# A change to a kernel

A Trainium2 kernel in raw Bass for eight cores. Each change is traced through the code before it is run; then its result is given, and at the end why.

## The inputs

From the reference program:

~~~python
D_MODEL = 2048
BATCH = 1
SEQ = 512
DEPTH = 1
N_HEADS_A = 8
HEAD_DIM_A = 128
D_A = N_HEADS_A * HEAD_DIM_A
MOBA_BLOCK = 256
MOBA_TOPK = 3
Q_CHUNK = 32
N_BUCKETS = 32
MAX_DISTANCE = 128
N_HEADS_B = 8
QK_DIM_B = 128
V_DIM_B = 128
D_B_QK = N_HEADS_B * QK_DIM_B
D_B = N_HEADS_B * V_DIM_B
RET_CHUNK = 128
ROT_BASE = 10000.0
D_PLE = 256
EPS = 1e-6
SPLIT_SIZES = (D_A, D_A, D_A, D_A, D_B_QK, D_B_QK, D_B, D_B, D_MODEL, D_MODEL)
D_IN = sum(SPLIT_SIZES)
kernel_name = 'hybrid_moba_retention_gated_block'
_drawn_inputs = setup_inputs
def setup_inputs(seed: int = 0) -> dict:
    key = jax.random.key(seed)
    ks = jax.random.split(key, 13)
    f32 = jnp.float32
    nrm = lambda k, shape, s: jax.random.normal(k, shape, f32) * s
    return {
        'x': nrm(ks[0], (BATCH, SEQ, D_MODEL), 1.0),
        'p': nrm(ks[1], (DEPTH, BATCH, SEQ, D_PLE), 1.0),
        'g_mix': 1.0 + nrm(ks[2], (DEPTH, D_MODEL), 0.02),
        'w_in': nrm(ks[3], (DEPTH, D_MODEL, D_IN), D_MODEL ** -0.5),
        'w_a': nrm(ks[4], (DEPTH, D_A, D_MODEL), D_A ** -0.5),
        'w_b': nrm(ks[5], (DEPTH, D_B, D_MODEL), D_B ** -0.5),
        'w_out': nrm(ks[6], (DEPTH, D_MODEL, D_MODEL), D_MODEL ** -0.5),
        'g_ple': 1.0 + nrm(ks[7], (DEPTH, D_MODEL), 0.02),
        'w_ple_gate': nrm(ks[8], (DEPTH, D_MODEL, D_MODEL), D_MODEL ** -0.5),
        'w_ple_proj': nrm(ks[9], (DEPTH, D_PLE, D_MODEL), D_PLE ** -0.5),
        'rel_bias': nrm(ks[10], (N_BUCKETS, N_HEADS_A), 0.5),
        'g_final': 1.0 + nrm(ks[11], (D_MODEL,), 0.02),
    }
def setup_inputs(seed=0):
    import zlib
    import numpy as np
    out = dict(_drawn_inputs(seed))
    spreads = {}
    factors = {'g_mix': 4.705, 'g_ple': 8.0, 'rel_bias': 3.112, 'g_final': 2.905}
    for name, (base, spread) in spreads.items():
        noise = np.random.default_rng([zlib.crc32(name.encode()), seed]).standard_normal(out[name].shape)
        drawn = base * np.exp(spread * noise) if base else spread * noise
        out[name] = __import__('jax').numpy.asarray(drawn.astype(out[name].dtype))
    for name, factor in factors.items():
        out[name] = (out[name] * factor).astype(out[name].dtype)
    return out
~~~

## The kernel

This version passes the check below. Parts that the changes do not touch are left out, as marked.

~~~python
from contextlib import ExitStack
import numpy as np
import concourse.bass as bass
from concourse import mybir
CORES = 8
P = 128
S, D = 512, 2048
NH, DH = 8, 128
D_A = NH * DH
D_PLE = 256
EPS = 1e-6
BUCKETS, MAX_DISTANCE = 32, 128
BLOCK = 256
ROT_BASE = 10000.0
MASK = -1.0e30
BIG = 1.0e38
KT = D // P
TT = S // P
OWN = S // CORES
PER = OWN // TT
CH = 512
STEP = 2 * CH
PAIRS = NH // 2
CHUNKS = KT // 2
REV = S + PER
WIDTH = [(TT - kt) * P for kt in range(TT)]
SEEN = [sum(WIDTH[:kt]) for kt in range(TT + 1)]
F32, F32R = mybir.dt.float32, mybir.dt.float32r
ACT = mybir.ActivationFunctionType
ALU = mybir.AluOpType
AX = mybir.AxisListType
COPY = ACT.Copy
SCALE = float(DH) ** -0.5
UNITS = [("q_b", "h", KT), ("q_a", "h", KT), ("z_b", "h", KT), ("z_a", "h", KT), ("g_b0", "h", KT), ("g_b1", "h", KT),
         ("g_a0", "h", KT), ("g_a1", "h", KT), ("ple0", "p", 2), ("ple1", "p", 2), ("b0", "y_b", NH), ("b1", "y_b", NH),
         ("a0", "y_a", NH), ("a1", "y_a", NH), ("out0", "m", KT), ("out1", "m", KT), ("gate0", "x1", KT),
         ("gate1", "x1", KT)]
UNIT = {name: i for i, (name, *_) in enumerate(UNITS)}
ACC = {"q_b": 4, "q_a": 5, "z_b": 4, "z_a": 5, "g_b0": 4, "g_b1": 4, "g_a0": 4, "g_a1": 4, "ple0": 4, "ple1": 4, "b0": 4,
       "b1": 5, "a0": 0, "a1": 2, "out0": 4, "out1": 5, "gate0": 0, "gate1": 3}
TURN_BANK, SCORE_BANK, FOLD_BANK, MEAN_BANK = 6, 7, 5, 2
Y_BANK = 7, 1
RING = 9
HIS = 3
CTX_RING = 3
X_SLOTS, EXTRA_SLOTS = 16, 4
LONG = {"own": 0.87, "keys": 5.45, "fold": 0.87, "fold_turn": 0.45, "scores_a": 3.5, "ctx": 1.75, "val": 0.87,
        "unit_turn": 0.45, "scores_b": 0.87, "turn_p": 0.45, "turn_a": 0.4, "x_rms": 1.7, "y_turn": 0.45}
BLOCK_LONG = 1.52
BLOCKS = "own", "keys", "fold", "val", "xT", "xn"
LEAD = 4.0
SPLIT_AHEAD = 4
class Plan:
    def __init__(self):
        self.entries, self.due = [], []
        self.pe, self.dma, self.s = 9.0, 3.0, 0
        self.own = []
        self.hold = False
    def emit(self, kind, *rest):
        if kind in BLOCKS:
            self.entries.append((kind, self.s) + rest)
            self.s += 1
            self.dma += BLOCK_LONG
        else:
            self.entries.append((kind,) + rest)
        self.pe += LONG.get(kind, 0.0)
    def flush(self, everything=False):
        while self.due and (everything or self.due[0][0] <= self.pe):
            self.emit(*self.due.pop(0)[1])
    def job(self, delay, *entry):
        self.due.append((self.pe + delay, entry))
        self.due.sort(key=lambda d: d[0])
    def step(self, kind, *rest):
        self.emit(kind, *rest)
        self.hold = False
        self.flush()
    def split(self, *block):
        at, passed = len(self.entries), 0
        while at and self.entries[at - 1][0] not in ("keys", "x_square", "split") and passed < SPLIT_AHEAD:
            at -= 1
            passed += self.entries[at][0] in BLOCKS
        self.entries.insert(at, ("split",) + block)
    def want(self, *names):
        for name in names:
            self.own += [(UNIT[name], k) for k in range(UNITS[UNIT[name]][2])]
    def own_step(self):
        u, k = self.own.pop(0)
        self.emit("own", u, k)
        self.flush()
        name, _, steps = UNITS[u]
        if k == steps - 1:
            self.hold = True
            self.job(0.1, "unit_out", u)
            if name[:2] == "q_" or name[0] == "a" or name[:3] == "out":
                self.job(1.4, "unit_turn", u)
                self.job(2.0, "unit_in", u)
            if name[:4] == "gate":
                self.job(1.0, "unit_in", u)
    def fill(self, most=99, least=0):
        n = 0
        while self.own and n < most and (n < least or (not self.hold and self.dma + BLOCK_LONG <= self.pe - LEAD)):
            self.own_step()
            n += 1
def make_plan():
    plan = Plan()
    step, job, fill = plan.step, plan.job, plan.fill
    plan.emit("load", "gains")
    plan.want("q_b", "q_a", "z_b", "z_a", "g_b0", "g_b1", "g_a0", "g_a1", "ple0", "ple1")
    for k in range(CHUNKS):
        plan.split("xT", k)
        plan.split("keys", 0, k)
        plan.emit("xT", k)
        step("keys", 0, k)
        plan.emit("x_square", k)
        if k == 0:
            for name in ("x_f", "eyes", "x_tok"):
                plan.emit("load", name)
            plan.dma += 3.0
            job(0.0, "own_scale")
            job(3.0, "own_rms")
        if k == 3:
            plan.emit("load", "bias")
            plan.emit("load", "turn")
            plan.dma += 2.0
            job(0.0, "bias_row")
        if k == 5:
            plan.emit("load", "decay")
            plan.dma += 3.0
        if k:
            fill()
    job(3.0, "x_rms")
    for j in range(4):
        job(0.0, "k_turn", 0, j)
        job(2.0 + 0.1 * j, "k_sum", 0, j)
    fill(least=6)
    plan.flush()
    for k in range(CHUNKS):
        plan.split("keys", 1, k)
        step("keys", 1, k)
        if k == 1:
            for i in range(2):
                at = 7.0 * i + 4.0
                for delay, name in ((0.0, "scores_b"), (1.2, "decay"), (2.4, "turn_b"), (3.4, "p_b")):
                    job(at + delay, name, i)
        if k == 5:
            plan.emit("load", "bias_table")
        fill()
    for j in range(4):
        job(0.0, "k_turn", 1, j)
        job(2.0 + 0.1 * j, "k_sum", 1, j)
    for i in range(2):
        at = 7.0 * i + 10.0
        for delay, name in ((0.0, "scores_b"), (1.2, "decay"), (2.4, "turn_b"), (3.4, "p_b")):
            job(at + delay, name, 2 + i)
    def context(n):
        step("ctx", n)
        plan.emit("ctx_out", n)
    def turn(c, g):
        plan.emit("fold_turn", c, g)
        plan.emit("fold_in", c, g)
    def fold(c, g):
        step("fold", c, g)
        plan.emit("fold_out", c, g)
    values = []
    def value():
        if values:
            step("val", values.pop(0))
    def scores(c):
        plan.emit("xn", c)
        step("scores_a", c)
        plan.emit("split", "xn", c)
    d = 0
    for c in range(CHUNKS):
        fold(c, 0)
        fill(most=1, least=1)
        value()
        fill(least=1)
        fold(c, 1)
        fill(most=2)
        value()
        fill(least=0 if c else 1)
        turn(c, 0)
        if c >= 4:
            context(d)
            values.append(d)
        if c:
            scores(c - 1)
        else:
            fill(least=1)
        turn(c, 1)
        if c >= 4:
            context(d + 1)
            values.append(d + 1)
            d += 2
    fill(most=1, least=1)
    value()
    fill(least=1)
    value()
    context(d)
    values.append(d)
    scores(CHUNKS - 1)
    for b in range(TT):
        at = 3.2 * b
        for delay, name in ((0.0, "soft"), (2.6, "exp"), (3.4, "norm"), (5.4, "turn_a"), (6.2, "p_a")):
            job(at + delay, name, b)
    context(d + 1)
    values.append(d + 1)
    d += 2
    for d in range(d, 2 * KT, 2):
        fill(most=1, least=1)
        value()
        fill(least=1)
        value()
        if d == KT:
            job(0.3, "y_out", 0)
            job(3.0, "y_turn", 0)
            job(3.6, "y_in", 0)
            plan.flush(everything=True)
        if d == KT + 4:
            plan.want("b0", "b1")
            plan.emit("load", "g_rows")
        fill()
        context(d)
        context(d + 1)
        values += [d, d + 1]
    fill(most=1, least=1)
    value()
    fill(most=1, least=1)
    value()
    job(0.3, "y_out", 1)
    job(1.4, "y_turn", 1)
    job(2.0, "y_in", 1)
    while plan.own:
        plan.own_step()
    plan.flush(everything=True)
    plan.want("a0", "a1")
    while plan.own:
        plan.own_step()
    for name in ("out", "gate"):
        pair = UNIT[name + "0"], UNIT[name + "1"]
        plan.own = [(u, k) for half in range(2) for u in pair for k in range(half * KT // 2, (half + 1) * KT // 2)]
        if name == "gate":
            job(2.5, "x1_rms")
        while plan.own:
            plan.own_step()
    plan.flush(everything=True)
    plan.emit("finish")
    return plan.entries
PLAN = make_plan()
STREAM = [e for e in PLAN if e[0] in BLOCKS]
WEIGHTS = [e for e in STREAM if e[0] not in ("xT", "xn")]
W_OF = {(e[0],) + e[2:]: w for w, e in enumerate(WEIGHTS)}
S_OF = {(e[0],) + e[2:]: e[1] for e in STREAM}
SPLIT_OF = {e[1:]: n for n, e in enumerate(e for e in PLAN if e[0] == "split")}
RING_SLOT = X_SLOTS
HI_SLOT = RING_SLOT + RING
EXTRA_SLOT = HI_SLOT + HIS
SLOTS = EXTRA_SLOT + EXTRA_SLOTS
def share_slots():
    lands, highs = {}, {}
    free = [(RING_SLOT + i, None) for i in range(RING)]
    high = [(HI_SLOT + i, None) for i in range(HIS)]
    queue = list(range(len(STREAM)))
    def give():
        while free and queue:
            lands[queue.pop(0)] = free.pop(0)
    splits_left = 2 * CHUNKS
    for e in PLAN:
        give()
        if e[0] == "split" and S_OF[e[1:]] not in lands:
            raise ValueError(f"{e} comes before a slot for its block")
        if e[0] == "split" and e[1] == "keys":
            highs[S_OF[e[1:]]] = high.pop(0)
            splits_left -= 1
        if e[0] in ("own", "fold", "val", "keys"):
            former = "step", W_OF[(e[0],) + e[2:]]
            free.append((lands[e[1]][0], former))
            if e[0] == "keys":
                (high if len(high) < splits_left else free).append((highs[e[1]][0], former))
        elif e[0] == "split" and e[1] in ("xT", "xn"):
            free.append((lands[S_OF[e[1:]]][0], (e[1], e[2])))
        elif e[0] == "scores_a" and e[1] == CHUNKS - 1:
            free += [(EXTRA_SLOT + i, ("scores_a", e[1])) for i in range(EXTRA_SLOTS)]
        elif e[0] == "ctx" and e[1] >= KT and e[1] % 2:
            i = (e[1] - KT) // 2
            free += [(i, ("ctx", e[1])), (CHUNKS + i, ("ctx", e[1]))]
    give()
    return lands, highs
LANDS, HIGHS = share_slots()
def own_positions(core):
    i, tile = np.arange(OWN) // TT, np.arange(OWN) % TT
    return P * (TT - 1 - tile) + PER * core + PER - 1 - i
def shape_constants(core):
    f = np.float32
    pos = own_positions(core)
    dist = int(pos[0]) - np.arange(REV)
    n = np.maximum(dist, 0)
    exact = BUCKETS // 2
    large = exact + (np.log(np.maximum(n, 1).astype(f) / f(exact)) / f(np.log(MAX_DISTANCE / exact))
                     * f(BUCKETS - exact)).astype(np.int32)
    bucket = np.where(n < exact, n, np.minimum(large, BUCKETS - 1))
    onehot = ((np.arange(BUCKETS)[:, None] == bucket[None]) & (dist >= 0)[None]).astype(f)
    mask = np.broadcast_to(np.where(dist >= 0, f(0), f(MASK)), (NH, REV)).astype(f)
    theta = (f(1) / (f(ROT_BASE) ** np.linspace(0, 1, DH // 2, dtype=f))).astype(f)
    ang = (np.arange(S, dtype=f)[:, None] * theta[None]).astype(f).T
    cos, sin = np.cos(ang).astype(f), np.sin(ang).astype(f)
    cos, sin = np.concatenate([cos, cos]), np.concatenate([-sin, sin])
    gamma = 1.0 - 2.0 ** (-5.0 - np.arange(NH))
    diff = pos[:, None] - np.arange(S)[None, :]
    decay = np.where(diff >= 0, gamma[:, None, None] ** np.maximum(diff, 0), 0.0).astype(f)
    decay = decay.reshape(PAIRS, P, S).transpose(1, 0, 2)
    eye, own = np.eye(P, dtype=f), np.eye(OWN, dtype=f)
    turn = np.stack([cos, sin], axis=1)
    eyes = np.concatenate([eye, np.tile(own, (2, 2))], axis=1)
    return {"c_onehot": onehot, "c_mask": mask, "c_turn": turn, "c_turn_own": np.ascontiguousarray(turn[:, :, pos]),
            "c_decay": np.ascontiguousarray(decay), "c_eyes": eyes}
def hybrid_block(nc, w_stream, x_t, x_n, x_f, x_tok, p_own, gains, g_final, rel_bias, c_onehot, c_mask, c_turn, c_turn_own,
                 c_decay, c_eyes, out):
    bias_row = nc.dram_tensor("bias_row", [NH, REV], F32)
    top = [(nc.sbuf_base + 31) // 32 * 32]
    def place(name, shape, dt=F32):
        offset = top[0]
        top[0] += (4 * int(np.prod(shape[1:])) + 31) // 32 * 32
        assert top[0] <= nc.sbuf_usable_end, (name, top[0], nc.sbuf_usable_end)
        return nc.alloc_sbuf_tensor_at(name, shape, dt, offset=offset), offset
    def overlay(base, size):
        used = [0]
        def put(name, shape, dt=F32):
            offset = base + used[0]
            used[0] += 4 * int(np.prod(shape[1:]))
            assert used[0] <= size, (name, used[0], size)
            return nc.alloc_sbuf_tensor_at(name, shape, dt, offset=offset)
        return put
    KIB = 1024
# ... lines 335 to 342 left out
    over_slots, over_raw = overlay(x_at, 4 * STEP * SLOTS), overlay(x_at, 4 * STEP * SLOTS)
    slots = [over_slots(f"slot{i}", [P, STEP], F32R) for i in range(SLOTS)]
    raw = [over_raw(f"raw{i}", [P, STEP]) for i in range(SLOTS)]
    k_rot, k_at = place("k_rot", [P, 4, S])
# ... lines 347 to 413 left out
    with ExitStack() as ctx:
        bank = [ctx.enter_context(nc.psum_tensor(f"bank{i}", [P, CH], F32)) for i in range(8)]
        key_banks, turn_bank, score_bank, fold_bank = bank[0:4], bank[TURN_BANK], bank[SCORE_BANK], bank[FOLD_BANK]
        moba = bank[0][:, :], bank[1][:, 0:WIDTH[1]], bank[2][:, 0:WIDTH[2]], bank[1][:, WIDTH[1]:CH]
        def sem(name):
            return ctx.enter_context(nc.semaphore(name))
        raw_landed = {slot: sem(f"raw_landed{slot}") for slot in sorted({slot for slot, _ in LANDS.values()})}
        gains_landed, own_landed, row_landed = sem("gains_landed"), sem("own_landed"), sem("row_landed")
        eyes_landed, bias_in_landed, turn_landed = sem("eyes_landed"), sem("bias_in_landed"), sem("turn_landed")
# ... lines 423 to 439 left out
        fold_out_done, fold_turned, qk_hi_ready, qk_lo_ready = (sem("fold_out_done"), sem("fold_turned"), sem("qk_hi_ready"),
                                                                sem("qk_lo_ready"))
        scores_a_done, scaled, gate_summed = sem("scores_a_done"), sem("scaled"), sem("gate_summed")
        gate_finite, cap_ready, biased, max_ready = sem("gate_finite"), sem("cap_ready"), sem("biased"), sem("max_ready")
        exp_done, row_inv_ready, probs_a_ready, p_a_turned = (sem("exp_done"), sem("row_inv_ready"), sem("probs_a_ready"),
                                                              sem("p_a_turned"))
        pA_hi_ready, pA_lo_ready = sem("pA_hi_ready"), sem("pA_lo_ready")
        ctx_done, ctx_ready = sem("ctx_done"), sem("ctx_ready")
        y_squared, y_root, y_inv_ready = sem("y_squared"), sem("y_root"), sem("y_inv_ready")
        y_gated, y_normed, y_turned, y_ready = sem("y_gated"), sem("y_normed"), sem("y_turned"), sem("y_ready")
        b_gated, a_gated, merged_ready, m_ready = sem("b_gated"), sem("a_gated"), sem("merged_ready"), sem("m_ready")
        x1_ready, x1_squared, x1_f_ready = sem("x1_ready"), sem("x1_squared"), sem("x1_f_ready")
        x1_summed, x1_root, inv1_ready, inv1_half_ready = (sem("x1_summed"), sem("x1_root"), sem("inv1_ready"),
                                                           sem("inv1_half_ready"))
        gate_tanh, gate_added, x2_ready, x2_squared, x2_scaled = (sem("gate_tanh"), sem("gate_added"), sem("x2_ready"),
                                                                  sem("x2_squared"), sem("x2_scaled"))
        x2_summed, x2_root, inv2_ready, result_ready = sem("x2_summed"), sem("x2_root"), sem("inv2_ready"), sem("result_ready")
        out_stored = sem("out_stored")
        block = ctx.enter_context(nc.Block())
        def blocks(tile):
            return tile.rearrange("p (b t) -> p b t", t=OWN)
        def tiles(row):
            return row.rearrange("p (j c) -> p j c", c=P)
        def per_token(row):
            return row.unsqueeze(1).broadcast_to([P, NH, OWN])
        def raw_of(s):
            return raw[LANDS[s][0]][:, :]
        def landing(s):
            slot = LANDS[s][0]
            return raw_landed[slot], 16 * sum(LANDS[t][0] == slot for t in range(s + 1))
        def raw_wait(eng, s):
            semaphore, value = landing(s)
            eng.wait_ge(semaphore, value)
        def acc_of(unit):
            return bank[ACC[UNITS[unit][0]]]
        emptied = {"q_b": (nat_ready, 1), "q_a": (nat_ready, 2), "z_b": (z_ready, 1), "z_a": (z_ready, 2),
                   "g_b0": (g_ready, 1), "g_b1": (g_ready, 2), "g_a0": (g_ready, 3), "g_a1": (g_ready, 4),
                   "ple0": (ple_ready, 1), "ple1": (ple_ready, 2), "b0": (b_gated, 1), "b1": (b_gated, 2),
                   "a0": (a_gated, 1), "a1": (a_gated, 2), "out0": (x1_ready, 1), "out1": (x1_ready, 2)}
        def unit_done(eng, unit):
            eng.wait_ge(step_done, W_OF["own", unit, UNITS[unit][2] - 1] + 1)
        def context_bank(n):
            return bank[3 if n % 2 == 0 or n < KT // 2 else FOLD_BANK if n < KT else 0]
        turn_units = [e[1] for e in PLAN if e[0] == "unit_turn"]
        def parts_of(kind, *rest):
            if kind == "xT":
                k = rest[0]
                return [t[:, 2 * k:2 * k + 2, :].rearrange("p k n -> p (k n)") for t in (xT_hi, xT_lo)]
            if kind == "xn":
                k = rest[0]
                return [t[:, 2 * k:2 * k + 2, :, :].rearrange("p k t n -> p (k t n)") for t in (xn_hi, xn_lo)]
            s = S_OF[(kind,) + rest]
            return slots[HIGHS[s][0]][:, :], slots[LANDS[s][0]][:, :]
        def pB_part(weights, kt, pair):
            n = TT - kt
            part = weights[:, SEEN[kt]:SEEN[kt] + n * P].rearrange("p (b h t) -> p h b t", b=n, h=NH)
            return part[:, 2 * pair:2 * pair + 2, :, :]
        def turned_pair(kt):
            n = TT - kt
            part = score_bank[:, kt * P:(kt + 1) * P].rearrange("p (h t b) -> p h b t", h=2, b=TT)
            return part[:, :, 0:n, :]
        turned_fold = turn_bank[:, :].rearrange("p (f n b) -> p f b n", f=2, b=TT)
        def by_block(folded, c, g):
            half = CH // TT // 2
            return folded[:, c % 2, :, :].rearrange("p f (b n) -> p f b n", b=TT)[:, :, :, g * half:(g + 1) * half]
        def pA_part(weights, kt, b):
            return weights[:, SEEN[kt] + b * P:SEEN[kt] + (b + 1) * P]
        @block.sync
        def _(sp):
            def slot_empty(former):
                if former is None:
                    return
                kind, i = former
                if kind == "step":
                    sp.wait_ge(step_done, i + 1)
                elif kind == "scores_a":
                    sp.wait_ge(scores_a_done, i + 1)
                elif kind == "ctx":
                    sp.wait_ge(ctx_done, i + 1)
                else:
                    sp.wait_ge(lo_ready, SPLIT_OF[kind, i] + 1)
                    if kind == "xT":
                        sp.wait_ge(x_squared, i + 1)
            w = 0
            for e in PLAN:
                kind = e[0]
                if kind in BLOCKS:
                    s = e[1]
                    slot_empty(LANDS[s][1])
                    if kind == "xT":
                        src = x_t[e[2]]
                    elif kind == "xn":
                        src = x_n[e[2]]
                    else:
                        src = w_stream[w]
                        w += 1
                    semaphore, _ = landing(s)
                    sp.dma_start(raw_of(s), src).then_inc(semaphore, 16)
                elif kind == "load":
                    what = e[1]
                    if what == "gains":
                        sp.dma_start(g_cols[:, :, :], gains).then_inc(gains_landed, 16)
                    elif what == "x_f":
                        sp.dma_start(h[:, :, :], x_f).then_inc(own_landed, 16)
                    elif what == "eyes":
                        sp.dma_start(eyes[:, :], c_eyes).then_inc(eyes_landed, 16)
                    elif what == "x_tok":
                        sp.dma_start(x_row[:, :, :], x_tok).then_inc(row_landed, 16)
                    elif what == "bias":
                        sp.dma_start(rel_sb[:, :], rel_bias).then_inc(bias_in_landed, 16)
                        sp.dma_start(onehot[:, :], c_onehot).then_inc(bias_in_landed, 16)
                        sp.dma_start(mask_row[:, :], c_mask).then_inc(bias_in_landed, 16)
                        sp.dma_start(p_sb[:, :, :], p_own).then_inc(p_landed, 16)
                    elif what == "turn":
# ... lines 554 to 573 left out
        def _(pool):
            pool.wait_ge(inv_x_ready, 1)
            pool.wait_ge(decay_landed, 16)
            for pair in range(PAIRS):
                for i in range(2):
                    if i:
                        pool.wait_ge(decay_scaled, 2 * pair + 1)
                    pool.tensor_tensor(decay[:, pair, :], decay[:, pair, :], inv_x[:, :], ALU.mult
                                       ).then_inc(decay_scaled, 1)
        @block.tensor
        def _(pe):
            def passes(acc, st_hi, st_lo, mv_hi, mv_lo, first, last):
                pe.matmul(acc, st_hi, mv_hi, start=first, stop=False)
                pe.matmul(acc, st_hi, mv_lo, start=False, stop=False)
                return pe.matmul(acc, st_lo, mv_hi, start=False, stop=last)
            def split_ready(*what):
                pe.wait_ge(hi_ready, SPLIT_OF[what] + 1)
                pe.wait_ge(lo_ready, SPLIT_OF[what] + 1)
            def halves(acc, st, left, right, first, last):
                pe.matmul(acc[0:OWN, :], st, left, start=first, stop=last)
                return pe.matmul(acc[OWN:P, :], st, right, start=first, stop=last)
            def key_bank_empty(n):
                pe.wait_ge(k_cos, n + 1)
                pe.wait_ge(k_swapped, 2 * (n + 1))
            def own_step(s, u, k):
                name, operand, steps = UNITS[u]
                if k == 0:
                    former = [other for other, *_ in UNITS[:u] if ACC[other] == ACC[name]]
                    if former:
                        pe.wait_ge(*emptied[former[-1]])
                    elif name == "q_a":
                        pe.wait_ge(bias_added, 2)
                    if name == "b1":
                        pe.wait_ge(ctx_ready, KT)
                    if name in ("a0", "gate1"):
                        pe.wait_ge(ctx_ready, 2 * KT)
                    if name == "a1":
                        pe.wait_ge(pA_lo_ready, TT)
                    if operand == "h":
                        pe.wait_ge(h_ready, 1)
                    elif operand == "p":
                        pe.wait_ge(p_landed, 16)
                    elif operand in ("y_a", "y_b"):
                        pe.wait_ge(y_ready, 1 if operand == "y_b" else 2)
                if operand == "m" and k in (0, KT // 2):
                    pe.wait_ge(m_ready, 1 if k == 0 else 2)
                if operand == "x1" and k in (0, KT // 2):
                    pe.wait_ge(x1_f_ready, 1 if k == 0 else 2)
                raw_wait(pe, s)
                st = {"h": h, "p": p_sb, "y_a": y_a, "y_b": y_b, "m": m_f, "x1": x1_f}[operand]
                halves(acc_of(u), st[:, k, :], raw_of(s)[:, 0:CH], raw_of(s)[:, CH:], k == 0, k == steps - 1
                       ).then_inc(step_done, 1)
            def keys_step(half, k):
                split_ready("xT", k)
                split_ready("keys", half, k)
                hi, lo = parts_of("keys", half, k)
                for kk in range(2):
                    for j in range(4):
                        if k == 0 and kk == 0 and half:
                            key_bank_empty(j)
                        cols = slice(kk * CH + j * DH, kk * CH + (j + 1) * DH)
                        mm = passes(key_banks[j][:, :], hi[:, cols], lo[:, cols],
                                    xT_hi[:, 2 * k + kk, :], xT_lo[:, 2 * k + kk, :],
                                    k == 0 and kk == 0, k == CHUNKS - 1 and kk == 1)
                mm.then_inc(step_done, 1)
            def fold_step(s, c, g):
# ... lines 640 to 653 left out
            def scores_a_step(c):
                pe.wait_ge(qk_lo_ready, 2 * (c + 1))
                if c == 0:
                    key_bank_empty(7)
                for f in range(2):
                    ft = 2 * c + f
                    hi, lo = tiles(qk_hi[:, c % 2, f, :]), tiles(qk_lo[:, c % 2, f, :])
                    for b in range(TT):
                        w = WIDTH[b]
                        mm = passes(moba[b], hi[:, b, :], lo[:, b, :], xT_hi[:, ft, 0:w], xT_lo[:, ft, 0:w],
                                    ft == 0 and b < 3, ft == KT - 1 and b != 1)
                mm.then_inc(scores_a_done, 1)
            def ctx_bank(n):
                return context_bank(n)
            def ctx_step(n):
                br, d = divmod(n, KT)
                if d == 0:
                    if br == 0:
                        pe.wait_ge(pB_lo_ready, PAIRS)
                    else:
                        pe.wait_ge(pA_lo_ready, TT)
                if br == 0 and d % 2 == 0:
                    split_ready("xn", d // 2)
                if ctx_bank(n) is fold_bank:
                    pe.wait_ge(fold_out_done, 2 * CHUNKS)
# ... lines 679 to 687 left out
            def val_step(s, n):
                br, d = divmod(n, KT)
                pe.wait_ge(ctx_ready, n + 1)
                if d == 0:
                    if br == 0:
                        pe.wait_ge(pB_lo_ready, PAIRS)
                    else:
                        pe.wait_ge(pA_lo_ready, TT)
                raw_wait(pe, s)
                acc = bank[Y_BANK[br]]
                for i in range(PAIRS):
                    for w in range(2):
                        head = 2 * i + w
                        mm = pe.matmul(acc[w * OWN:(w + 1) * OWN, i * P:(i + 1) * P], ctx_sb[:, n % CTX_RING, head * OWN:(head + 1) * OWN],
                                       raw_of(s)[:, head * DH:(head + 1) * DH], start=d == 0 and i == 0,
                                       stop=d == KT - 1 and i == PAIRS - 1)
                mm.then_inc(step_done, 1)
            def turn_row(row):
                for j in range(4):
                    mm = pe.transpose(turn_bank[:, j * P:(j + 1) * P], row[:, j * P:(j + 1) * P], ident)
                return mm
            pe.wait_ge(consts_set, 2)
            for e in PLAN:
                kind = e[0]
                if kind == "own":
                    own_step(*e[1:])
                elif kind == "keys":
                    keys_step(*e[2:])
                elif kind == "fold":
                    fold_step(*e[1:])
                elif kind == "val":
                    val_step(*e[1:])
                elif kind == "scores_a":
                    scores_a_step(e[1])
                elif kind == "ctx":
                    ctx_step(e[1])
                elif kind == "own_rms":
                    pe.wait_ge(own_squared, 1)
                    pe.wait_ge(eyes_landed, 16)
                    pe.matmul(turn_bank[:, 0:1], join, own_ss[:, :], start=True, stop=True).then_inc(own_summed, 1)
                elif kind == "bias_row":
                    pe.wait_ge(bias_in_landed, 48)
                    for i in range(2):
                        part = slice(i * REV // 2, (i + 1) * REV // 2)
                        acc = (score_bank, bank[ACC["q_a"]])[i]
                        pe.matmul(acc[0:NH, 0:REV // 2], rel_sb[:, :], onehot[:, part], start=True, stop=True
                                  ).then_inc(bias_mm, 1)
                elif kind == "x_rms":
                    pe.wait_ge(x_summed, CHUNKS - 1)
                    pe.wait_ge(bias_added, 1)
# ... lines 738 to 740 left out
                    mm.then_inc(x_mean_done, 1)
                elif kind == "scores_b":
                    pair = e[1]
                    pe.wait_ge(q_rotated, 1)
# ... lines 745 to 749 left out
                    for w in range(2):
                        mm = pe.matmul(score_bank[w * OWN:(w + 1) * OWN, :], q_b[:, 2 * pair + w, :],
                                       k_rot[:, (2 * pair + w) % 4, :], start=True, stop=True)
                    mm.then_inc(scores_b_done, 1)
                elif kind == "turn_b":
                    pe.wait_ge(probs_b_ready, e[1] + 1)
                    for kt in range(TT):
                        mm = pe.transpose(score_bank[:, kt * P:(kt + 1) * P], probs[:, kt * P:(kt + 1) * P], ident)
                    mm.then_inc(p_b_turned, 1)
                elif kind == "fold_turn":
                    n = 2 * e[1] + e[2]
                    pe.wait_ge(fold_out_done, n + 1)
                    if n:
                        pe.wait_ge(qk_lo_ready, n)
                    else:
                        pe.wait_ge(q_a_ready, 1)
                        pe.wait_ge(q_rotated, 1)
                    for f in range(2):
                        for i in range(2):
                            to, of = (2 * f + i) * P, (2 * i + f) * P
                            mm = pe.transpose(turn_bank[:, to:to + P], nat[:, n % 2, of:of + P], ident)
                    mm.then_inc(fold_turned, 1)
                elif kind == "turn_a":
                    b = e[1]
                    pe.wait_ge(probs_a_ready, b + 1)
                    for kt in range(TT - b):
                        mm = pe.transpose(moba[b][:, kt * P:(kt + 1) * P], probs_a[:, SEEN[b] + kt * P:SEEN[b] + (kt + 1) * P],
                                          ident)
                    mm.then_inc(p_a_turned, 1)
                elif kind == "y_turn":
                    br = e[1]
                    if br == 0:
                        pe.wait_ge(qk_lo_ready, 2 * CHUNKS)
                        pe.wait_ge(y_normed, 1)
                    else:
                        pe.wait_ge(y_ready, 1)
                        pe.wait_ge(y_gated, 2)
                    turn_row(y_row).then_inc(y_turned, 1)
                elif kind == "unit_turn":
                    u = e[1]
                    name = UNITS[u][0]
                    n = turn_units.index(u)
                    if name in ("q_b", "q_a"):
                        pe.wait_ge(nat_ready, n + 1)
# ... lines 794 to 830 left out
        def _(act):
            act.wait_ge(consts_set, 2)
            act.activation(root_warm[:, :], eps_col[:, :], ACT.Square)
            for e in PLAN:
                kind = e[0]
                if kind == "split":
# ... lines 837 to 839 left out
                    raw_wait(act, s)
                    if what[0] == "xT":
                        i = what[1]
                        act.wait_ge(gains_landed, 16)
# ... lines 844 to 847 left out
                    else:
                        if what[0] == "xn":
                            act.wait_ge(scores_a_done, what[1] + 1)
                        elif HIGHS[s][1] is not None:
                            act.wait_ge(step_done, HIGHS[s][1][1] + 1)
                        act.activation(hi, raw_of(s), COPY).then_inc(hi_ready, 1)
                elif kind == "x_square":
                    i = e[1]
                    if i >= 3:
                        act.wait_ge(x_summed, i - 2)
                    raw_wait(act, S_OF["xT", i])
                    act.activation(x_sq[:, 1 + i % 2 if i else 0, :], raw_of(S_OF["xT", i]), ACT.Square).then_inc(x_squared, 1)
                elif kind == "own_scale":
                    act.wait_ge(row_landed, 16)
# ... lines 862 to 866 left out
                elif kind == "bias_row":
                    act.wait_ge(bias_added, 2)
                    act.dma_start(bias_row[:, :], bias_vec[:, :]).then_inc(bias_stored, 16)
                elif kind == "x_rms":
                    act.wait_ge(x_mean_done, 1)
                    act.activation(inv_x[:, :], score_bank[:, :], ACT.Sqrt, bias=eps_col[:, :], scale=1.0 / D
                                   ).then_inc(x_root, 1)
                elif kind == "unit_out":
# ... lines 875 to 898 left out
                    elif name[:4] == "gate":
# ... lines 900 to 903 left out
                        if i:
                            act.activation(root_warm[:, :], eps_col[:, :], ACT.Sqrt)
                elif kind == "unit_in":
                    u = e[1]
                    name = UNITS[u][0]
                    if name in ("q_b", "q_a"):
# ... lines 910 to 912 left out
                        else:
                            act.wait_ge(q_cos, 1)
                            for to, at in ((0, 64), (64, 0)):
                                act.activation(q_swap[to:to + 64, :, :], blocks(turn_bank[at:at + 64, :]), COPY
                                               ).then_inc(q_swapped, 1)
                    elif name in ("a0", "a1"):
# ... lines 919 to 926 left out
                elif kind == "k_turn":
# ... lines 928 to 931 left out
                    act.wait_ge(k_cos, n + 1)
                    for to, at in ((0, 64), (64, 0)):
                        act.activation(k_swap[to:to + 64, j, :], key_banks[j][at:at + 64, :], COPY).then_inc(k_swapped, 1)
                elif kind == "p_b":
                    pair = e[1]
# ... lines 937 to 942 left out
                elif kind == "fold_out":
                    n = 2 * e[1] + e[2]
                    act.wait_ge(step_done, W_OF[("fold",) + e[1:]] + 1)
                    if n >= 2:
                        act.wait_ge(fold_turned, n - 1)
                    act.activation(nat[:, n % 2, :], fold_bank[:, :], COPY).then_inc(fold_out_done, 1)
                elif kind == "fold_in":
# ... lines 950 to 954 left out
                    act.activation(by_block(qk_hi, c, g), turned_fold, COPY).then_inc(qk_hi_ready, 1)
                elif kind == "exp":
                    b = e[1]
                    act.wait_ge(max_ready, b + 1)
                    part = probs_a[:, SEEN[b]:SEEN[b + 1]]
                    act.activation(part, part, ACT.Exp, bias=neg_max[:, b:b + 1], accum_out=row_sum[:, b:b + 1]
                                   ).then_inc(exp_done, 1)
                elif kind == "p_a":
                    b = e[1]
                    act.wait_ge(p_a_turned, b + 1)
# ... lines 965 to 967 left out
                elif kind == "ctx_out":
                    n = e[1]
                    act.wait_ge(ctx_done, n + 1)
                    if n >= CTX_RING:
                        act.wait_ge(step_done, W_OF["val", n - CTX_RING] + 1)
                    acc = context_bank(n)
                    act.activation(ctx_sb[:, n % CTX_RING, :].rearrange("p (n b) -> p n b", b=TT),
                                   acc[:, :].rearrange("p (b n) -> p n b", b=TT), COPY, scale=gmix_col[:, n % KT:n % KT + 1]
                                   ).then_inc(ctx_ready, 1)
                elif kind == "y_out":
                    if e[1] == 0:
                        act.wait_ge(step_done, W_OF["val", KT - 1] + 1)
                        act.wait_ge(probs_a_ready, TT)
                        act.wait_ge(p_a_turned, TT)
# ... lines 982 to 1001 left out
        def _(dve):
            dve.memset(eps_col[:, :], EPS).then_inc(consts_set, 1)
            dve.memset(ones[:, :], 1.0).then_inc(consts_set, 1)
            for e in PLAN:
# ... lines 1006 to 1115 left out
                elif kind == "k_turn":
                    half, j = e[1:]
                    dve.wait_ge(step_done, W_OF["keys", half, CHUNKS - 1] + 1)
                    dve.wait_ge(turn_landed, 32)
                    if half:
# ... lines 1121 to 1150 left out
                elif kind == "soft":
# ... lines 1152 to 1154 left out
                    if b == 0:
                        dve.wait_ge(scores_a_done, CHUNKS)
                        dve.wait_ge(table_landed, 16 * NH)
                        dve.wait_ge(probs_b_ready, PAIRS)
                    dve.tensor_tensor(part, moba[b], inv_x[:, 0:w], ALU.mult).then_inc(scaled, 1)
                    dve.wait_ge(scaled, b + 1)
                    if b < 2:
                        dve.tensor_reduce(gate_sum[:, :], part[:, 0:BLOCK], AX.X, ALU.add).then_inc(gate_summed, 1)
# ... lines 1163 to 1172 left out
                    else:
                        dve.tensor_tensor(part, part, rel, ALU.add).then_inc(biased, 1)
                        dve.wait_ge(biased, b + 3)
                    dve.tensor_reduce(neg_max[:, b:b + 1], part, AX.X, ALU.max, negate=True).then_inc(max_ready, 1)
                elif kind == "norm":
                    b = e[1]
# ... lines 1179 to 1184 left out
                elif kind == "p_a":
                    b = e[1]
                    dve.wait_ge(pA_hi_ready, b + 1)
                    for kt in range(TT - b):
                        done = dve.tensor_tensor(pA_part(pA_lo, kt, b), moba[b][:, kt * P:(kt + 1) * P],
                                                 pA_part(pA_hi, kt, b).bitcast(F32), ALU.subtract)
                    done.then_inc(pA_lo_ready, 1)
                elif kind == "y_out":
                    br = e[1]
                    dve.wait_ge(step_done, W_OF["val", br * KT + KT - 1] + 1)
                    dve.wait_ge(z_ready, 2)
                    dve.wait_ge(y_turned if br else y_squared, 1)
# ... lines 1197 to 1218 left out
def own_columns(w):
    return w.reshape(P, 4, 2, P).transpose(0, 2, 1, 3).reshape(P, STEP)
def stream_blocks(w_in, w_a, w_b, w_out, w_pg, w_pp):
    at = {name: i * D_A for i, name in enumerate(["q_a", "k_a", "v_a", "z_a", "q_b", "k_b", "v_b", "z_b"])}
# ... lines 1223 to 1252 left out
def to_rows(x):
    return np.ascontiguousarray(x.reshape(OWN, 2, 4, 2, P).transpose(3, 0, 1, 2, 4).reshape(P, 2, CH))
def unpack(rows):
    return rows.reshape(2, OWN, 2, 4, P).transpose(1, 2, 3, 0, 4).reshape(OWN, D)
def kernel(**inputs):
# ... lines 1258 to 1282 left out
    args = {name: nc.dram_tensor(f"in_{name}", a.shape, F32, kind="ExternalInput").ap() for name, a in maps[0].items()}
    out = nc.dram_tensor("out", [P, 2, CH], F32, kind="ExternalOutput").ap()
# ... lines 1285 to 1292 left out
~~~

## The check

Each version is built for the chip and then run in the instruction-level simulator with its race detector on. The run must end, and the outputs must be finite and agree with the reference within bounds. A version can fail by a data race, a semaphore race, a deadlock, NaN or inf, wrong values, a read of memory that it has not written, or a refusal by the build. The simulator fills memory that was never written with NaN and refuses most reads of bytes that still belong to an earlier tile. The race detector takes semaphore waits and drains, with what follows from them, as order. Queue order serves between TensorE's matmuls and transposes, except in the row-tile case below; on another engine it does not order a compute instruction's write after an earlier compute instruction's read, whatever the distance. It also counts as data races, when nothing orders them, two engines on one PSUM bank and 32-partition quadrant, reads included; two matmuls from different row tiles of one tiling mode into one bank and quadrant; and two Pool instructions in which different Q7 cores both read or both write the same 16 partitions, the cores being counted from each operand's start partition. A wait on an engine's compute instruction covers its earlier compute instructions. Most reads of SBUF or PSUM bytes last written under another tensor's name are refused, padding included.

## Change 1, to the kernel above

~~~diff
--- before.py
+++ after.py
@@ -44,18 +44,21 @@
 HIS = 3
 CTX_RING = 3
 X_SLOTS, EXTRA_SLOTS = 16, 4
-LONG = {"own": 0.87, "keys": 5.45, "fold": 0.87, "fold_turn": 0.45, "scores_a": 3.5, "ctx": 1.75, "val": 0.87,
-        "unit_turn": 0.45, "scores_b": 0.87, "turn_p": 0.45, "turn_a": 0.4, "x_rms": 1.7, "y_turn": 0.45}
-BLOCK_LONG = 1.52
+LONG = {"own": 0.87, "keys": 5.6, "fold": 0.9, "fold_turn": 0.6, "scores_a": 3.85, "ctx": 2.0, "val": 0.9,
+        "unit_turn": 0.65, "scores_b": 1.0, "turn_b": 0.6, "turn_a": 0.55, "x_rms": 2.0, "y_turn": 0.6}
+DRAWN_OUT, DRAWN_OUT_END = 1.06, 180.0
+BLOCK_LONG = 1.53
 BLOCKS = "own", "keys", "fold", "val", "xT", "xn"
 LEAD = 4.0
 SPLIT_AHEAD = 4
+BLOCK_AHEAD = 3
+KEPT = 6
 class Plan:
     def __init__(self):
         self.entries, self.due = [], []
         self.pe, self.dma, self.s = 9.0, 3.0, 0
         self.own = []
-        self.hold = False
+        self.hold, self.keep = False, 0
     def emit(self, kind, *rest):
         if kind in BLOCKS:
             self.entries.append((kind, self.s) + rest)
@@ -63,7 +66,7 @@
             self.dma += BLOCK_LONG
         else:
             self.entries.append((kind,) + rest)
-        self.pe += LONG.get(kind, 0.0)
+        self.pe += LONG.get(kind, 0.0) * (DRAWN_OUT if self.pe < DRAWN_OUT_END else 1.0)
     def flush(self, everything=False):
         while self.due and (everything or self.due[0][0] <= self.pe):
             self.emit(*self.due.pop(0)[1])
@@ -92,13 +95,14 @@
             self.hold = True
             self.job(0.1, "unit_out", u)
             if name[:2] == "q_" or name[0] == "a" or name[:3] == "out":
-                self.job(1.4, "unit_turn", u)
-                self.job(2.0, "unit_in", u)
+                late = 1.6 if name[:2] == "q_" else 0.0
+                self.job(1.4 + late, "unit_turn", u)
+                self.job(2.0 + late, "unit_in", u)
             if name[:4] == "gate":
                 self.job(1.0, "unit_in", u)
     def fill(self, most=99, least=0):
         n = 0
-        while self.own and n < most and (n < least or (not self.hold and self.dma + BLOCK_LONG <= self.pe - LEAD)):
+        while len(self.own) > self.keep and n < most and (n < least or (not self.hold and self.dma + BLOCK_LONG <= self.pe - LEAD)):
             self.own_step()
             n += 1
 def make_plan():
@@ -128,7 +132,7 @@
             plan.dma += 3.0
         if k:
             fill()
-    job(3.0, "x_rms")
+    job(5.0, "x_rms")
     for j in range(4):
         job(0.0, "k_turn", 0, j)
         job(2.0 + 0.1 * j, "k_sum", 0, j)
@@ -200,8 +204,8 @@
     values.append(d)
     scores(CHUNKS - 1)
     for b in range(TT):
-        at = 3.2 * b
-        for delay, name in ((0.0, "soft"), (2.6, "exp"), (3.4, "norm"), (5.4, "turn_a"), (6.2, "p_a")):
+        at = 5.0 * b
+        for delay, name in ((0.0, "soft"), (3.6, "exp"), (4.4, "norm"), (8.0, "turn_a"), (8.8, "p_a")):
             job(at + delay, name, b)
     context(d + 1)
     values.append(d + 1)
@@ -213,11 +217,11 @@
         value()
         if d == KT:
             job(0.3, "y_out", 0)
-            job(3.0, "y_turn", 0)
-            job(3.6, "y_in", 0)
-            plan.flush(everything=True)
+            job(7.0, "y_turn", 0)
+            job(7.6, "y_in", 0)
         if d == KT + 4:
             plan.want("b0", "b1")
+            plan.keep = KEPT
             plan.emit("load", "g_rows")
         fill()
         context(d)
@@ -227,8 +231,8 @@
     value()
     fill(most=1, least=1)
     value()
-    job(0.3, "y_out", 1)
-    job(1.4, "y_turn", 1)
+    job(0.1, "y_out", 1)
+    job(1.2, "y_turn", 1)
     job(2.0, "y_in", 1)
     while plan.own:
         plan.own_step()
@@ -246,7 +250,17 @@
     plan.flush(everything=True)
     plan.emit("finish")
     return plan.entries
+def queue_order(plan):
+    order = []
+    for e in plan:
+        if e[0] in BLOCKS or e[0] == "load":
+            at, passed = len(order), 0
+            while e[0] in ("xT", "keys", "xn") and at and order[at - 1][0] == "own" and passed < BLOCK_AHEAD:
+                at, passed = at - 1, passed + 1
+            order.insert(at, e)
+    return order
 PLAN = make_plan()
+QUEUE = queue_order(PLAN)
 STREAM = [e for e in PLAN if e[0] in BLOCKS]
 WEIGHTS = [e for e in STREAM if e[0] not in ("xT", "xn")]
 W_OF = {(e[0],) + e[2:]: w for w, e in enumerate(WEIGHTS)}
@@ -260,7 +274,7 @@
     lands, highs = {}, {}
     free = [(RING_SLOT + i, None) for i in range(RING)]
     high = [(HI_SLOT + i, None) for i in range(HIS)]
-    queue = list(range(len(STREAM)))
+    queue = [e[1] for e in QUEUE if e[0] in BLOCKS]
     def give():
         while free and queue:
             lands[queue.pop(0)] = free.pop(0)
@@ -287,6 +301,8 @@
     give()
     return lands, highs
 LANDS, HIGHS = share_slots()
+LANDINGS = {s: 1 + sum(LANDS[t][0] == LANDS[s][0] for t in before) for before, s in
+            ((order[:i], s) for order in [[e[1] for e in QUEUE if e[0] in BLOCKS]] for i, s in enumerate(order))}
 def own_positions(core):
     i, tile = np.arange(OWN) // TT, np.arange(OWN) % TT
     return P * (TT - 1 - tile) + PER * core + PER - 1 - i
@@ -465,8 +481,7 @@
         def raw_of(s):
             return raw[LANDS[s][0]][:, :]
         def landing(s):
-            slot = LANDS[s][0]
-            return raw_landed[slot], 16 * sum(LANDS[t][0] == slot for t in range(s + 1))
+            return raw_landed[LANDS[s][0]], 16 * LANDINGS[s]
         def raw_wait(eng, s):
             semaphore, value = landing(s)
             eng.wait_ge(semaphore, value)
@@ -520,8 +535,7 @@
                     sp.wait_ge(lo_ready, SPLIT_OF[kind, i] + 1)
                     if kind == "xT":
                         sp.wait_ge(x_squared, i + 1)
-            w = 0
-            for e in PLAN:
+            for e in QUEUE:
                 kind = e[0]
                 if kind in BLOCKS:
                     s = e[1]
@@ -531,8 +545,7 @@
                     elif kind == "xn":
                         src = x_n[e[2]]
                     else:
-                        src = w_stream[w]
-                        w += 1
+                        src = w_stream[W_OF[(kind,) + e[2:]]]
                     semaphore, _ = landing(s)
                     sp.dma_start(raw_of(s), src).then_inc(semaphore, 16)
                 elif kind == "load":
~~~

### Trace

1. The hunks in order.
- Constants: `LONG` costs change, and the key `turn_p` becomes `turn_b`. `DRAWN_OUT`, `BLOCK_LONG` 1.53, `BLOCK_AHEAD` and `KEPT` are set.
- `emit`: `pe` grows 1.06 times as fast below 180.
- `own_step`: q_ turns come 1.6 later.
- `fill`: stops at `self.keep` owns.
- `make_plan`: `x_rms` at 5.0. The softmax jobs get spacing 5.0, with `turn_a` at 8.0 and `p_a` at 8.8.
- At `d == KT`: the y_turn/y_in delays grow and `plan.flush(everything=True)` goes. At KT+4, `keep` = 6. `y_out` 1 and `y_turn` 1 come 0.2 earlier.
- `queue_order`/`QUEUE`: DMA order differs from PLAN order, with xT/keys/xn passing up to three owns. `share_slots`, `LANDINGS`, `landing`, the sync loop and the `w_stream` index follow it.

2. Stream order and landing counts. Does a landing value still match its DMA? `LANDINGS[s]` is 1 plus the number of earlier blocks in QUEUE order on the same slot, and `sp` issues `for e in QUEUE`, so the n-th DMA on a slot gives 16n. The source is `w_stream[W_OF[(kind,) + e[2:]]]`, which is PLAN numbering, as `step_done` is. Slots are granted from the same QUEUE list, and each reuse carries its former through `slot_empty`. That agrees.

3. A block moved ahead of three owns takes a slot sooner. Could an own find no slot? Displacement is at most three owns per moved block and the ring has nine slots. `share_slots` raises for a split without a slot, and an own without one would be a KeyError. The whole grant sequence was not run by hand, so a small doubt stays.

4. The removed flush. Which waits relied on it? `ctx_step` begins, for `br, d = divmod(n, KT)` with d == 0 and br == 1, with `pe.wait_ge(pA_lo_ready, TT)`. So `ctx` 16 needs pA_lo_ready = 4. The count comes from DVE `p_a`, one per b, each behind `pA_hi_ready`. ACT's `p_a` waits `p_a_turned >= b + 1`, which PE's `turn_a` b increments. Hence all four `turn_a` entries must precede `ctx` 16 in PLAN, since PE walks PLAN in order. The old flush emitted every due job before `context(16)`. Now only `pe` time decides, and it can be computed.

5. Are own steps left after `scores(7)` to add time? The wanted owns are 16·8 + 2·2 = 132. Running `fill` (an own is taken while pe − dma ≥ 5.53):
- First key half, k = 1..7: 6, 5, 1, 4 (hold at 16), 2, 4, 5 owns, total 27. `fill(least=6)` makes 33.
- Second half: 6, 9 (hold at 48), 11, 5 (hold at 64), 10, 6 (hold at 80), 8, 6, total 94, with pe about 196.6, past 180, so the factor is 1.0 from there.
- Fold chunks c = 0..7 end at 98, 100, 102, 104, 108, 114, 124, 130.

6. Check of the sensitive point, c = 7 after the second fold with 128 owns done.
- Blocks: 8 xT + 16 keys + 16 fold + 6 xn + 5 val + 128 own = 179, so dma = 3 + 8 + 273.87 = 284.87.
- Raw PE cost: 89.6 + 111.36 + 1.3 + 2.0 + 6.4 + 14.4 + 4.5 + 8.4 + 23.1 + 12 = 273.06. With the start of 9 and about 9.71 from the factor, pe is 291.77.
- The gap is 6.90, so `fill(most=2)` takes two owns (6.90, then 6.24, both at least 5.53), reaching 130, the end of `ple0`.
- After the loop `fill(most=1, least=1)` takes 131 and, after a value step, `fill(least=1)` takes 132. The own list is empty before `scores(7)`, and `plan.want("b0", "b1")` comes only at d = 20.

7. Time from T, the `pe` after `scores(7)`. `turn_a` falls due at T + 8, 13, 18 and 23. Each step emits first, then flushes.
- `context(9)`: 2.0.
- d = 10: val 8 at 2.9, val 9 at 3.8, ctx at 5.8 and 7.8; no `turn_a` yet.
- d = 12: val at 8.7, `turn_a` 0 emitted, 9.25; val 10.15; ctx 12.15; ctx 14.15, `turn_a` 1 emitted, 14.70.
- d = 14: val 15.6, val 16.5; ctx 18.5, `turn_a` 2 emitted, 19.05; ctx 21.05.
- d = 16: val 14 at 21.95, val 15 at 22.85.

The sum agrees: seven ctx 14.0 + eight val 7.2 + three turn_a 1.65 = 22.85. `turn_a` 3 is due at 23.0, so it stays in `due`.

8. Does anything flush before `ctx` 16? At d == KT only `job(...)` calls remain; `job` appends and sorts without emitting. `fill()` sees an empty `own`, so it takes no step. `context(16)` calls `step("ctx", 16)`, whose `emit` precedes its `flush`. PLAN therefore holds `ctx` 16 and, later, `turn_a` 3.

9. Run of it on the engines. PE reaches `ctx` 16 and waits for pA_lo_ready 4. Blocks b = 0..2 give at most 3. The fourth needs p_a_turned 4, which only PE's own later `turn_a` 3 gives. ACT's `y_out` 0 also waits `p_a_turned, TT`, so it stops too. No other printed increment of `pA_lo_ready` exists: the DVE `p_a` branch gives `done.then_inc(pA_lo_ready, 1)` once per b. The cycle is PE on itself through ACT and DVE. Part of `ctx_step` is left out, but the wait is among its printed first lines, ahead of the gap.

10. The remaining places, briefly. The later y_turn 0 keeps `qk_lo_ready` and `y_normed` waits on PE. `keep` = 6 leaves b0/b1 owns for the first `while plan.own` loop, which ignores `keep`. The q_ turns move later but keep their `nat_ready` wait. Neither offers a way round step 9.

11. Forecast. The certain fault is the self-wait of PE at `ctx` 16, since program order puts `turn_a` 3 behind it on every schedule. The margin is 0.15 in plan time and rests on the own list being empty after T, which step 6 supports with room (6.90 against 5.53). A slot refusal at build (step 3) is only a remote possibility. The run should stop in a deadlock.

Verdict before the run: it deadlocks (chance of passing: 6 in 100).

### Result

The version deadlocked.

~~~text
DeadlockException: Deadlock detected!
simulate(): machine quiescent with 18 timeline(s) still parked — deadlock:
  Core 0: DVE waits for ACT, ACT waits for PE, PE waits for DVE.
  Core 0: DVE is stuck at I-4141 (TensorScalarPtr, kernel.py:1210): y_squared (Sem201) is 0 and must be >= 1. ACT I-3683 (Activation, kernel.py:996) would ad
~~~

## Trying a fix

Steps 7 to 9 found it. DVE, stuck at I-4141 for y_squared (Sem201), and ACT, due to supply it at I-3683, are both in y_out 0. The remaining link is PE at ctx 16. Softmax jobs must drain at d == KT before the y jobs are queued.

~~~diff
--- before.py
+++ after.py
@@ -217,4 +217,5 @@
         value()
         if d == KT:
+            plan.flush(everything=True)
             job(0.3, "y_out", 0)
             job(7.0, "y_turn", 0)
~~~

The flush emits turn_a 3 and p_a 3 before ctx 16, and before y_out 0 on ACT and DVE. The y_turn and y_in delays stay: counted from T + 23.4 they fall due at T + 30.4 and T + 31.0 and follow ctx 18 at T + 31.2, ahead of b0 at d = 20. No block moves across another. The remaining risk is a race or wait in left-out y_out lines, now beside ctx 16, that the deadlock hid. Chance of passing: 84 in 100.

The patched version passed the check.

The pass confirms that draining the softmax jobs before `ctx` 16 ends the deadlock, and no second fault showed in the simulator; the patched version was not run on a chip. It cures the fault. It restores a flush that the change removed, but above the y jobs, so their later delays stay. The try asks for more than this cycle needs: by the printed waits, only `turn_a` 3 had to stand ahead of `ctx` 16, and draining the other softmax jobs with it is a simple way to get that. `ctx` 0 still relies on plan time alone for its `pB_lo_ready, PAIRS`; a flush there would guard it too.

## Why change 1 failed

PE, ACT and DVE each walk PLAN in order, so when an engine waits for a count, every entry which that engine itself must run before the count can be reached must stand ahead of the wait. This comes from the code's three `for e in PLAN` loops. Before the change, `plan.flush(everything=True)` at d == KT emitted every queued job, due or not. A chip would hang as well (not run); the Trainium skill's hang guide lists unsatisfiable semaphore waits as a cause.

The trace in hindsight. Steps 7 and 8 decided it and hold: 14.0 + 7.2 + 1.65 = 22.85 against 23.0, and `job` only queues. Step 6 recounts: raw 273.06, gap 6.90, own list empty before `scores(7)`.

Step 9 found PE and ACT rightly but did not say that DVE parks in its own `y_out` 0: that job is due at T + 23.15, ahead of `p_a` 3 at T + 23.8. The two instructions that the message names lie in left-out lines; the printed waits of `y_out` on ACT and DVE, just above those lines, place them there. `ctx_step` is partly left out, yet the wait used is printed. The doubt in step 3 is settled, since the build placed every block and the patched version ran to its end.

To carry over. When a plan whose entries several engines walk in order loses a full flush, or its job delays grow, compare the plan time of each queued entry that the waiting engine must itself run for a count with that of the entry that waits for the count, since a queued job is emitted only after the step that passes its due time.
